# A change to a kernel

A Trainium2 kernel in raw Bass. Each change is traced through the code before it is run; then its result is given, and at the end why.

## The inputs

From the reference program:

~~~python
D_MODEL = 1024
BATCH = 1
SEQ = 512
DEPTH = 1
HEAD_DIM = 64
SSD_HEADS = 16
SSD_GROUPS = 2
SSD_STATE = 128
SSD_CONV = 4
SSD_CHUNK = 128
SSD_WIDTH = SSD_HEADS * HEAD_DIM
SSD_BC_WIDTH = SSD_GROUPS * SSD_STATE
SSD_XBC_WIDTH = SSD_WIDTH + 2 * SSD_BC_WIDTH
FOX_HEADS = 16
FOX_WIDTH = FOX_HEADS * HEAD_DIM
Q_BLOCK = 128
MIX_WIDTH = SSD_WIDTH + FOX_WIDTH
D_FF = 2816
FFN_CONV = 3
NORM_EPS = 1e-6
Z_END = SSD_WIDTH
XBC_END = Z_END + SSD_XBC_WIDTH
DT_END = XBC_END + SSD_HEADS
Q_END = DT_END + FOX_WIDTH
K_END = Q_END + FOX_WIDTH
V_END = K_END + FOX_WIDTH
IN_COLS = V_END + FOX_HEADS
PLE_DIM = 256
EPS = 1e-6
RET_HEADS = 4
RET_DK = 128
RET_DV = 128
RET_CHUNK = 128
SWA_HEADS = 8
SWA_KV_HEADS = 2
SWA_GROUP = SWA_HEADS // SWA_KV_HEADS
SWA_HD = 64
WINDOW = 128
N_GROUPS = 4
EXPERTS_PER_GROUP = 8
N_EXPERTS = N_GROUPS * EXPERTS_PER_GROUP
EXPERT_FF = 256
TOP_K = 2
RET_QK = RET_HEADS * RET_DK
RET_V = RET_HEADS * RET_DV
SWA_Q = SWA_HEADS * SWA_HD
def setup_inputs(seed=0):
    out = dict(first_inputs(seed))
    for name, value in second_inputs(seed + 1).items():
        if name != "x":
            out[name + "_2"] = value
    return out
def setup_inputs(seed=0):
    import zlib
    import numpy as np
    out = dict(_drawn_inputs(seed))
    spreads = {}
    factors = {'fox_q_norm_w': 6.348,
     'fox_k_norm_w': 5.681,
     'ffn_conv_b': 2.714,
     'mix_norm_g_2': 3.065,
     'ret_gn_g_2': 5.331,
     'ret_gn_b_2': 5.211,
     'q_norm_g_2': 8.0,
     'k_norm_g_2': 6.74,
     'attn_sinks_2': 115.165,
     'ffn_norm_g_2': 2.806,
     'b_router_group_2': 18.085,
     'b_router_expert_2': 6.475,
     'ple_gate_norm_g_2': 38.424,
     'ple_norm_g_2': 125.081}
    for name, (base, spread) in spreads.items():
        noise = np.random.default_rng([zlib.crc32(name.encode()), seed]).standard_normal(out[name].shape)
        drawn = base * np.exp(spread * noise) if base else spread * noise
        out[name] = jnp.asarray(drawn.astype(out[name].dtype))
    for name, factor in factors.items():
        out[name] = (out[name] * factor).astype(out[name].dtype)
    return out
~~~

## The kernel

This version passes the check below. Parts that the changes do not touch are left out, as marked.

~~~python
from contextlib import ExitStack
import numpy as np
import concourse.bass as bass
from concourse import mybir
F32 = mybir.dt.float32
F32R = mybir.dt.float32r
BF16 = mybir.dt.bfloat16
I32 = mybir.dt.int32
ALU = mybir.AluOpType
ACT = mybir.ActivationFunctionType
AX = mybir.AxisListType
P = 128
S = 512
T = S // P
D = 1024
DC = D // P
# ... lines 17 to 32 left out
RING = 8
# ... lines 34 to 63 left out
COLS = {}
# ... lines 65 to 74 left out
class Chain:
    def __init__(self, eng, sem):
        self.eng, self.sem, self.n = eng, sem, 0
    def mark(self, ins):
        self.n += 1
        ins.then_inc(self.sem, 1)
        return self.n
    def wait(self, n=None):
        self.eng.wait_ge(self.sem, self.n if n is None else n)
    def link(self, ins):
        self.mark(ins)
        self.wait()
def bass_two_blocks(nc, x, cst_d, rows_d, mats_d, bias_d, ident_d, identb_d, maskT_d, maskL_d, rb_d, tri_d,
                    pT_d, wstream, wexp, out):
    ctx = ExitStack()
    with ctx:
        def sem(name):
            return ctx.enter_context(nc.semaphore(name))
# ... lines 93 to 96 left out
        X = at("X", [P, T, D], F32, 0)
        raw = at("raw", [P, RING, 512], F32, 16)
        hi = at("hi", [P, RING, 512], F32R, 32)
        lo = at("lo", [P, RING, 512], F32R, 48)
# ... lines 101 to 182 left out
        gs = [at(f"gs{b}", [P, 4, S], F32, A + o) for b, o in enumerate((32, 48))]
# ... lines 184 to 192 left out
        XE = at("XE", [P, 2, D], F32, A + 16)
        ple = at("ple", [P, T, D], F32, A + 24)
# ... lines 195 to 217 left out
        HT4h = at("HT4h", [P, DC, S], F32R, A + 44.25)
        HT4l = at("HT4l", [P, DC, S], F32R, A + 60.25)
        xn4 = at("xn4", [P, T, D], F32, A + 76.25)
        YG = at("YG", [P, 8, D], F32, A + 92.25)
        prow = at("prow", [P, D], F32, A + 124.25)
        psg = at("psg", [P, T, 512], F32, A + 128.25)
# ... lines 224 to 226 left out
        ye_d = nc.dram_tensor("ye_d", [2 * S, D], F32, kind="Internal").ap()
        ps = ctx.enter_context(nc.psum_tensor("ps", [P, 8, 512], F32))
        def bset(s):
            return ps[:, 4 * s:4 * s + 4, :]
        x_loaded, misc_loaded = [sem(f"x_loaded{t}") for t in range(T)], sem("misc_loaded")
        raw_full = [sem(f"raw_full{i}") for i in range(RING)]
        hi_ready, lo_ready, unit_used = sem("hi_ready"), sem("lo_ready"), sem("unit_used")
        act_c, dve_c, pool_c = sem("act_c"), sem("dve_c"), sem("pool_c")
        n_ss, n_ms, n_rstd, n_xn, n_tr, n_hi, ht_lo = [sem(s) for s in "n_ss n_ms n_rstd n_xn n_tr n_hi ht_lo".split()]
        cvA, cvD, xbc_ready, z_done = [sem(s) for s in "cvA cvD xbc_ready z_done".split()]
        dtf_v, dtf_e, dtf_s, dtf_l, dtf_cs, dte_a, dte_d, tok_mm, tok_ready, ddg, dec_mm = [
            sem(s) for s in ("dtf_v dtf_e dtf_s dtf_l dtf_cs dte_a dte_d tok_mm tok_ready "
                             "ddg dec_mm").split()]
        xs_tr, xs_ready, cb_mm, cb_ready, xdw, st_mm, st_ready, dcy, sc_ready, yd_mm, yo_mm, y_done = [
            sem(s) for s in ("xs_tr xs_ready cb_mm cb_ready xdw st_mm st_ready dcy sc_ready yd_mm yo_mm "
                             "y_done").split()]
        mix_tr, mix_hi, mix_lo = [sem(s) for s in "mix_tr mix_hi mix_lo".split()]
        qkv_copied, qk_ss, qk_ln, qk_n, qk_tr = [
            sem(s) for s in "qkv_copied qk_ss qk_ln qk_n qk_tr".split()]
        fx_qk, fx_nm, fx_exp, fx_pn, fx_t, fx_pA, fx_pD, fx_pv, fx_hi, fx_lo = [
            sem(s) for s in "fx_qk fx_nm fx_exp fx_pn fx_t fx_pA fx_pD fx_pv fx_hi fx_lo".split()]
        x_res = sem("x_res")
        fc_st, fcb_full = sem("fc_st"), [sem(f"fcb_full{i}") for i in range(4)]
        cum_full = [sem(f"cum_full{i}") for i in range(5)]
        ys_ss, ys_ms, ys_rs, ys_n = [sem(s) for s in "ys_ss ys_ms ys_rs ys_n".split()]
        yo_done, qT_done, kT_done, etok, ff_c = [
            sem(s) for s in "yo_done qT_done kT_done etok ff_c".split()]
        ffA, ffD, ff_sg, ff_g, ff_hi, ff_lo = [sem(s) for s in "ffA ffD ff_sg ff_g ff_hi ff_lo".split()]
        b2c, mats_loaded, rq_x, rk_tr, kz_ready, ry_mm, yr_t, yr_hi, yr_lo = [
            sem(s) for s in ("b2c mats_loaded rq_x rk_tr kz_ready ry_mm yr_t "
                             "yr_hi yr_lo").split()]
        rvar, rpow, s_tr = [
            sem(s) for s in "rvar rpow s_tr".split()]
        sx_l = sem("sx_l")
        m_t, m_r, m_s, sbias_loaded = [
            sem(s) for s in "m_t m_r m_s sbias_loaded".split()]
        lg_sb, lg_tr, xg_st, mb_ready, rk_mm, map_ready, map_mm, sidx_ready, x_tr, xt_d, xe_zero, o_full, o_mm = [
            sem(s) for s in ("lg_sb lg_tr xg_st mb_ready rk_mm map_ready map_mm sidx_ready x_tr xt_d xe_zero o_full o_mm"
                             ).split()]
# ... lines 266 to 272 stand in the diff
        r_d, r_e, route_loaded, e_sg, p_loaded, p_hi, p_lo, ple_done, p_sg = [
            sem(s) for s in "r_d r_e route_loaded e_sg p_loaded p_hi p_lo ple_done p_sg".split()]
        prow_loaded, out_ready, out_stored = [sem(s) for s in "prow_loaded out_ready out_stored".split()]
        block_cm = nc.Block()
        block = block_cm.__enter__()
        def col(name, i=0, n=1):
            c0 = COLS[name][0] + i
            return cst[:, c0:c0 + n]
        def col_at(name, i):
            return col(name, i) if isinstance(i, int) else cst[:, bass.ds(COLS[name][0] + i, 1)]
        def act_split(act, u, n=1):
            for i in range(u, u + n):
# ... lines 285 to 289 left out
                if i >= FIRST["pg0"]:
                    act.activation(hi[:, i % RING, :], raw[:, i % RING, :], ACT.Identity,
                                   scale=col("nple", i % 8)).then_inc(hi_ready, 1)
                else:
                    act.activation(hi[:, i % RING, :], raw[:, i % RING, :], ACT.Copy).then_inc(hi_ready, 1)
        def dve_split(dve, u, n=1):
            for i in range(u, u + n):
                dve.wait_ge(hi_ready, nth_split(i) + 1)
                if i >= FIRST["pg0"]:
                    dve.scalar_tensor_tensor(lo[:, i % RING, :], raw[:, i % RING, :], col("nple", i % 8),
                                             hi[:, i % RING, :].bitcast(F32), ALU.mult, ALU.subtract).then_inc(lo_ready, 1)
                    continue
                dve.tensor_tensor(lo[:, i % RING, :], raw[:, i % RING, :], hi[:, i % RING, :].bitcast(F32),
                                  ALU.subtract).then_inc(lo_ready, 1)
        def mm3(pe, o, ah, al, bh, bl, start, stop):
            pe.matmul(o, al, bh, start=start, stop=False)
            pe.matmul(o, ah, bl, start=False, stop=False)
            return pe.matmul(o, ah, bh, start=False, stop=stop)
        def pe_tokens(pe, u, nk, s, Lh, Ll, k0=0, ready=None, first=True, last=True, free=None):
            for c in range(nk):
                if ready is not None:
# ... lines 311 to 313 left out
                for t in range(T):
                    if free is not None and c == 0 and free[1] + t + 1 > 0:
                        pe.wait_ge(free[0], free[1] + t + 1)
                    mm = mm3(pe, ps[:, 4 * s + t, :], Lh[:, k0 + c, t * P:(t + 1) * P], Ll[:, k0 + c, t * P:(t + 1) * P],
                             hi[:, w, :], lo[:, w, :], first and c == 0, last and c == nk - 1)
                mm.then_inc(unit_used, 1)
        def pe_tokens_last(pe, u, s, Lh, Ll, k0):
            for t in range(T):
                for c in range(4):
# ... lines 323 to 325 left out
                    mm = mm3(pe, ps[:, 4 * s + t, :], Lh[:, k0 + c, t * P:(t + 1) * P], Ll[:, k0 + c, t * P:(t + 1) * P],
                             hi[:, w, :], lo[:, w, :], False, c == 3)
                if t < T - 1:
                    mm.then_inc(tok_out, 1)
                else:
                    mm.then_inc(unit_used, 4)
        def pe_features(pe, u, nk, s, Rh, Rl, ready=None, slot=None, free=None):
            for c in range(nk):
                if ready is not None:
                    pe.wait_ge(ready[0], ready[1] + c + 1)
                pe.wait_ge(lo_ready, u + (c + 1))
                w = ((u if slot is None else slot) + c) % RING
                for j in range(4):
                    if free is not None and c == 0:
                        pe.wait_ge(free[0], free[1] + j + 1)
                    mm = mm3(pe, ps[:, 4 * s + j, :], hi[:, w, j * P:(j + 1) * P], lo[:, w, j * P:(j + 1) * P],
                             Rh[:, c, :], Rl[:, c, :], c == 0, c == nk - 1)
                mm.then_inc(unit_used, 1)
        def act_norm(act, n, xnb, wname, HTh=HTh, between=lambda: None):
            for t in range(T):
                if n == 0:
                    act.wait_ge(x_loaded[t], 16)
                else:
                    act.wait_ge(x_res, XRES(n, t))
                act.activation(xnb[:, t, :], X[:, t, :], ACT.Square, accum_out=small[:, t:t + 1]).then_inc(n_ss, 1)
# ... lines 351 to 353 left out
            for c in range(DC):
                act.wait_ge(n_tr, DC * n + c + 1)
                act.activation(HTh[:, c, :], ps[:, c, :], ACT.Identity,
                               scale=col(wname, c)).then_inc(n_hi, 1)
# ... lines 358 to 360 left out
        def norm_scale(dve, n, t, xnb):
            dve.wait_ge(n_rstd, T * n + t + 1)
            dve.tensor_scalar(xnb[:, t, :], X[:, t, :], small[:, 8 + t:9 + t], None, ALU.mult).then_inc(n_xn, 1)
        def norm_rest(dve, n, wname, HTh=HTh, HTl=HTl):
            for c in range(DC):
                dve.wait_ge(n_hi, DC * n + c + 1)
                dve.scalar_tensor_tensor(HTl[:, c, :], ps[:, c, :], col(wname, c), HTh[:, c, :].bitcast(F32),
                                         ALU.mult, ALU.subtract).then_inc(ht_lo, 1)
        def dve_norm(dve, n, xnb, wname, between):
            for t in range(T):
                norm_mean(dve, n, t)
                if t:
                    norm_scale(dve, n, t - 1, xnb)
# ... lines 374 to 376 left out
        def dve_add_norm(dve, n, xnb, wname, name, s_):
            for t in range(T):
                if t < T - 1:
                    dve.wait_ge(tok_out, 3 * (n - 1) + t + 1)
                else:
                    dve.wait_ge(unit_used, FIRST[name] + UNITS[name])
                dve.tensor_tensor(X[:, t, 512:1024], X[:, t, 512:1024], ps[:, 4 * s_ + t, :], ALU.add).then_inc(x_res, 1)
# ... lines 384 to 392 left out
        def pe_norm(pe, n, xnb, free):
            for s_, v_ in free:
                pe.wait_ge(s_, v_)
            for t in range(T):
                pe.wait_ge(n_xn, T * n + t + 1)
                for c in range(DC):
                    tr = pe.transpose(ps[:, c, t * P:(t + 1) * P], xnb[:, t, c * P:(c + 1) * P], ident[:, :])
                    if t == T - 1:
                        tr.then_inc(n_tr, 1)
        def XRES(n, t):
            return 8 * n - T + t + 1 if n < 4 else 8 * (n - 1) + 2 * (t + 1)
        FG = ((0, ((3, 0),)), (2, ((2, 0), (0, 384))), (0, ((1, 0),)))
        NG_ = len(FG)
        FOFF = (0, 128, 384, 768)
        PTB = ((4, 0), (5, 0), (6, 0), (5, 384))
# ... lines 408 to 410 left out
        SO = (0, 128, 384, 640)
        def PE_B2(pe):
# ... lines 413 to 421 left out
            for c in range(T - 1):
                for h in range(RH):
                    tr = pe.transpose(ps[:, c, h * P:(h + 1) * P], rkT[:, h, c * P:(c + 1) * P], ident[:, :])
                tr.then_inc(rk_tr, 1)
# ... lines 426 to 451 left out
            for h in range(RH):
                for t in range(T):
                    tr = pe.transpose(ps[:, 4 + h, t * P:(t + 1) * P], yR[:, t, h * P:(h + 1) * P], ident[:, :])
                tr.then_inc(mix_tr, 1)
            for i in range(4):
                pe.wait_ge(lo_ready, U["skv"] + i + 1)
                w = (U["skv"] + i) % RING
                for t in range(T):
                    if i == 0:
                        pe.wait_ge(b2c, 17 + t)
                    for k_ in range(2):
                        c = 2 * i + k_
                        cc = slice(256 * k_, 256 * k_ + 256)
# ... lines 465 to 479 left out
            for c in range(4):
                for t in range(T):
                    tr = pe.transpose(ps[:, c, t * P:(t + 1) * P], sq[:, t, c * P:(c + 1) * P], ident[:, :])
                tr.then_inc(s_tr, 1)
            gates0(5, 7)
            for g in range(SKV):
                pe.wait_ge(qT_done, DC + g + 1)
                for t in range(T):
                    tr = pe.transpose(ps[:, g, t * P:(t + 1) * P], kd[:, t, g, :], ident[:, :])
                tr.then_inc(s_tr, 1)
# ... lines 490 to 500 left out
            def values(h):
# ... lines 502 to 504 left out
                for i in range(T):
# ... lines 506 to 508 left out
                    c0 = SO[i] + (P if i else 0)
# ... lines 510 to 523 left out
            for h in range(SH):
# ... lines 525 to 529 left out
                for k_ in range(7):
                    tr = pe.transpose(ps[:, 2 + k_ // 4, (k_ % 4) * P:(k_ % 4 + 1) * P],
                                      sPb[:, h % 2, k_ * P:(k_ + 1) * P], ident[:, :])
                tr.then_inc(fx_t, 1)
# ... lines 534 to 554 left out
        def ACT_B2(act, w, ch):
            U = FIRST
            act_norm(act, 2, xn2, "nmix2")
            def copy(dst, src, name, func=ACT.Copy, after=()):
                def piece():
                    act.wait_ge(unit_used, FIRST[name] + UNITS[name])
                    for s_, v_ in after:
                        act.wait_ge(s_, v_)
# ... lines 563 to 573 left out
            for h in range(RH):
                act.wait_ge(yr_t, h + 1)
                act.activation(yrh[:, h, :], ryt[:, h, :], ACT.Copy).then_inc(yr_hi, 1)
# ... lines 577 to 590 left out
            def transposed(h):
# ... lines 592 to 594 left out
                act.activation(sPT[:, 0:512], ps[:, 2, :], ACT.Copy).then_inc(fx_pA, 1)
            def output(h):
                act.wait_ge(fx_pv, H1 // 2 + h + 1)
                r = slice(HD * (h % 2), HD * (h % 2) + HD)
                act.activation(ysh[r, h // 2, :], ps[r, 2, :], ACT.Copy).then_inc(fx_hi, 1)
# ... lines 600 to 618 left out
            for b in range(2):
                w.upto((U["so1"], U["mo0"])[b] + 4)
                for j in range(4):
                    act.wait_ge(m_t, 4 * b + j + 1)
                    act.activation(MTh[:, 4 * b + j, :], t1[:, j, :], ACT.Copy).then_inc(mix_hi, 1)
# ... lines 624 to 626 left out
        def DVE_B2(dve, w, ch):
# ... lines 628 to 713 left out
            for h in range(RH):
                dve.wait_ge(yr_hi, h + 1)
                dve.tensor_tensor(yrl[:, h, :], ryt[:, h, :], yrh[:, h, :].bitcast(F32), ALU.subtract).then_inc(yr_lo, 1)
# ... lines 717 to 753 left out
            def output(h):
                r = slice(HD * (h % 2), HD * (h % 2) + HD)
                dve.wait_ge(fx_hi, H1 // 2 + h + 1)
                dve.tensor_tensor(ysl[r, h // 2, :], ps[r, 2, :], ysh[r, h // 2, :].bitcast(F32),
                                  ALU.subtract).then_inc(fx_lo, 1)
# ... lines 759 to 770 left out
            def merge(b, then1, then2):
# ... lines 772 to 787 left out
                for j in range(4):
                    dve.wait_ge(mix_hi, 2 * DC + 4 * b + j + 1)
                    dve.tensor_tensor(MTl[:, 4 * b + j, :], t1[:, j, :], MTh[:, 4 * b + j, :].bitcast(F32),
                                      ALU.subtract).then_inc(mix_lo, 1)
                w.upto(then2)
            def residual2(name, s_, b):
                def make(t):
                    def piece():
                        dve.wait_ge(unit_used, FIRST[name] + UNITS[name])
                        dve.tensor_tensor(X[:, t, b * 512:(b + 1) * 512], X[:, t, b * 512:(b + 1) * 512],
                                          ps[:, 4 * s_ + t, :], ALU.add).then_inc(x_res, 1)
# ... lines 799 to 807 left out
            dve.tensor_tensor(pTl[:, :, :], pTf[:, :, :], pTh[:, :, :].bitcast(F32), ALU.subtract).then_inc(p_lo, 1)
            w.upto(U["ple0"] + 2)
            DVE_MOE(dve, w, ch)
        def POOL_B2(pool):
# ... lines 812 to 818 left out
            for i, (h0, n) in enumerate(((0, 8), (8, 2))):
                pool.wait_ge(qk_ss, 2 + i)
                pool.tensor_tensor(sst[:, 2, :, h0:h0 + n], sst[:, 1, :, h0:h0 + n],
                                   small[:, 48:49].unsqueeze(2).broadcast_to([P, T, n]), ALU.pow).then_inc(rpow, 1)
            POOL_MOE(pool)
        def PE_MOE(pe):
            U = FIRST
            pe_norm(pe, 3, xn3, [(x_res, 24)])
            for u in range(2):
                pe.wait_ge(lo_ready, U["wr"] + u + 1)
                w = (U["wr"] + u) % RING
                for j in range(4):
                    c = 4 * u + j
                    pe.wait_ge(ht_lo, 24 + c + 1)
                    mm = mm3(pe, ps[:, 0, :], hi[:, w, j * P:(j + 1) * P], lo[:, w, j * P:(j + 1) * P],
# ... lines 834 to 836 left out
            for t in range(T):
                tr = pe.transpose(ps[:, 1, t * 36:(t + 1) * 36], LgT[:, t * P:(t + 1) * P], ident[0:36, 0:36])
            tr.then_inc(lg_tr, 1)
            pe.wait_ge(ht_lo, 32)
# ... lines 841 to 857 left out
            def turn(n):
# ... lines 859 to 861 left out
                for c in range(DC):
                    tr = pe.transpose(ps[:, c // 4, c % 4 * P:(c % 4 + 1) * P], XE[:, n % 2, c * P:(c + 1) * P], ident[:, :])
                tr.then_inc(x_tr, 1)
# ... lines 865 to 897 left out
            for n in range(TILES):
# ... lines 899 to 906 left out
                for j in range(2):
                    tr = pe.transpose(ps[:, 4, j * P:(j + 1) * P], hid[:, j * P:(j + 1) * P], ident[:, :])
                tr.then_inc(e_tr, 1)
            down(TILES - 1)
            PE_PLE(pe)
        def expert_slot(n):
            return slots[ORDER[n] % 2] if ORDER[n] < MAIN else slotO
        def PE_PLE(pe):
            U = FIRST
# ... lines 916 to 934 stand in the diff
                    mm.then_inc(tok_out, 1)
            pe.wait_ge(x_res, 26)
            pe.wait_ge(ye_a, TILES)
# ... lines 938 to 950 stand in the diff
            act.activation(pTh[:, :, :], pTf[:, :, :], ACT.Copy).then_inc(p_hi, 1)
            w.upto(FIRST["ple0"] + 2)
            act_norm(act, 3, xn3, "nffn2")
            w.upto(MOE_AT)
            act.wait_ge(unit_used, FIRST["wr"] + 2)
            act.activation(XE[:, :, :].rearrange("p a (c n) -> p (a c) n", n=P), ident[:, :].unsqueeze(1).broadcast_to([P, 2 * DC, P]),
                           ACT.Copy, scale=0.0).then_inc(xe_zero, 1)
            act.wait_ge(r_d, 2)
# ... lines 959 to 961 left out
            for b in range(2):
                act.wait_ge(unit_used, FIRST[f"ple{b}"] + 2)
                for t in range(T):
                    act.activation(ple[:, t, b * 512:(b + 1) * 512], ps[:, 4 + t, :], ACT.Copy).then_inc(b2c, 1)
# ... lines 966 to 969 left out
            for t in range(T):
                for b in range(2):
                    act.activation(slotO[:, 0, 2 * t + b, :], ple[:, t, b * 512:(b + 1) * 512], ACT.Square,
                                   accum_out=small[:, 24 + 2 * t + b:25 + 2 * t + b]).then_inc(b2c, 1)
            for part in (slotO[:, 0, 8:12, :], slotO[:, 1, :, :]):
                part = part.rearrange("p c (a n) -> p (c a) n", n=P)
                ins = act.activation(part, ident[:, :].unsqueeze(1).broadcast_to([P, part.shape[1], P]), ACT.Copy, scale=0.0)
                ins.then_inc(b2c, 1)
            def store(n):
# ... lines 979 to 981 left out
                act.activation(Ye[:, n % 2, 0:512], ps[:, 6, :], ACT.Copy).then_inc(ye_a, 1)
# ... lines 983 to 992 left out
                    store(n - 1)
            w.n = FIRST["pg0"]
            w.upto(FIRST["pg0"] + 4)
            store(TILES - 1)
            w.upto(FIRST["pg0"] + 8)
            ACT_PLE(act, w)
        def ACT_PLE(act, w):
            U = FIRST
# ... lines 1001 to 1017 stand in the diff
                    if b:
                        act.wait_ge(tok_out, 9 + t + 1)
# ... lines 1020 to 1026 stand in the diff
            dve.wait_ge(unit_used, U["wr"] + 2)
            dve.tensor_copy(LgT[:, :], ps[0:36, 0, :]).then_inc(lg_sb, 1)
            dve.wait_ge(lg_tr, 1)
            dve.wait_ge(route_loaded, 32)
            L = R[:, 0, :, :]
            dve.tensor_tensor(L, ps[:, 1, 0:4 * 36].rearrange("p (t n) -> p t n", t=T),
                              rb[:, 0:36].unsqueeze(1).broadcast_to([P, T, 36]), ALU.add).then_inc(r_d, 1)
            dve.wait_ge(r_d, 1)
            def first_of(v, n, k0, idx0=36):
                m = R[:, k0, :, 0:1]
                oh = R[:, k0 + 1, :, 0:n]
                ch.link(dve.tensor_reduce(m, v, AX.X, ALU.max))
                ch.link(dve.tensor_tensor(oh, v, m.broadcast_to([P, T, n]), ALU.is_ge))
                ch.link(dve.tensor_tensor(oh, oh, rb[:, 36:36 + n].unsqueeze(1).broadcast_to([P, T, n]), ALU.mult))
                ch.link(dve.tensor_reduce(R[:, k0 + 2, :, 0:1], oh, AX.X, ALU.max))
# ... lines 1042 to 1044 left out
            dve.tensor_tensor(R[:, 1, :, 0:4], L[:, :, 0:4], gmax.broadcast_to([P, T, 4]), ALU.subtract).then_inc(r_d, 1)
# ... lines 1046 to 1049 left out
            ch.link(dve.tensor_reduce(E, R[:, 3, :, 0:32].rearrange("p t (g e) -> p t e g", g=NG), AX.X, ALU.add))
# ... lines 1051 to 1054 left out
            dve.tensor_tensor(R[:, 9, :, 0:1], m2, m1, ALU.subtract).then_inc(r_d, 1)
            dve.wait_ge(r_e, 1)
            ch.link(dve.tensor_reduce(R[:, 6, :, 0:1], R[:, 2, :, 0:4], AX.X, ALU.add))
# ... lines 1058 to 1063 left out
            for k_, o in enumerate((o1, o2)):
                for g in range(NG):
                    ins = dve.tensor_tensor(R[:, 20 + k_, :, 8 * g:8 * g + 8], o, g1[:, :, g:g + 1].broadcast_to([P, T, 8]),
# ... lines 1067 to 1079 left out
            ch.link(dve.tensor_reduce(ov.unsqueeze(2), ovq[:, :, :].rearrange("p q e -> p e q"), AX.X, ALU.add))
            ch.link(dve.tensor_tensor_scan(inc, one, ov, 0.0, ALU.mult, ALU.add))
            ch.link(dve.tensor_tensor(base, inc, ov, ALU.subtract))
            rk, bs, ex, qq, fl, sl = [rq_w[:, i, :, :].unsqueeze(3) for i in range(6)]
            both = [P, 2, T, NE]
            for dst, v in ((rk, rank.unsqueeze(1)), (bs, base.unsqueeze(1).unsqueeze(1)),
                           (ex, rb[:, 44:76].unsqueeze(1).unsqueeze(1))):
                ch.link(dve.tensor_tensor(R[:, 17:19, :, 0:NE], R[:, 20:22, :, 0:NE], v.broadcast_to(both), ALU.mult))
                ch.link(dve.tensor_reduce(dst, R[:, 17:19, :, 0:NE], AX.X, ALU.add))
# ... lines 1089 to 1093 left out
            ch.link(dve.tensor_reduce(pairs(3), rkq[:, :, :], AX.X, ALU.add))
            ch.link(dve.scalar_tensor_tensor(bs, bs, NE - 1.0, qq, ALU.add, ALU.add))
            ch.link(dve.tensor_tensor(bs, bs, ex, ALU.subtract))
# ... lines 1097 to 1112 left out
            ch.link(dve.tensor_reduce(eoc[:, :].unsqueeze(2), eow[:, :, :], AX.X, ALU.add))
# ... lines 1114 to 1135 left out
                if n:
                    dve.wait_ge(dn_mm, n * 2)
                dve.tensor_copy(hT[:, :], ps[:, 4, 0:EF]).then_inc(e_hT, 1)
                if n == 2:
                    dve.wait_ge(b2c, 56)
                    ch.link(dve.tensor_tensor(small[:, 32:36], small[:, 24:32:2], small[:, 25:32:2], ALU.add))
                    dve.tensor_scalar(small[:, 36:40], small[:, 32:36], 1.0 / D, EPS, ALU.mult, ALU.add).then_inc(ys_ms, 1)
            w.n = U["pg0"]
            w.upto(U["pg0"] + 4)
# ... lines 1145 to 1177 stand in the diff
            low(3)
            DVE_PLE(dve, w, ch)
        def DVE_PLE(dve, w, ch):
            U = FIRST
            w.upto(U["pg1"] + 8)
            dve.wait_ge(ys_rs, 1 + 1)
            dve.wait_ge(prow_loaded, 16)
            for t in range(T):
                dve.scalar_tensor_tensor(ple[:, t, :], ple[:, t, :], small[:, 40 + t:41 + t], prow[:, :],
# ... lines 1187 to 1197 stand in the diff
            pool.dma_start(rb[:, :], rb_d).then_inc(route_loaded, 16)
            pool.dma_start(tri[:, :, :], tri_d).then_inc(route_loaded, 16)
            pool_norm(pool, 3)
            for t in range(T):
                pool.wait_ge(n_xn, 3 * T + t + 1)
                pool.dma_start(xg_d[t * P:(t + 1) * P, :], xn3[:, t, :]).then_inc(xg_st, 16)
            pool.wait_ge(xe_zero, 1)
            pool.wait_ge(xg_st, 16 * T)
            pool.wait_ge(sidx_ready, 1)
# ... lines 1207 to 1210 left out
            def scatter(n):
                pool.wait_ge(ye_a, n + 1)
                pool.wait_ge(ye_b, n + 1)
                pool.indirect_dma_start(ye_d, bass.IndirectOffsetOnAxis(ap=sidx[:, 1, ORDER[n]:ORDER[n] + 1], axis=0),
# ... lines 1215 to 1245 left out
        def _(sp):
            for t in range(T):
                sp.dma_start(X[:, t, :], x[t * P:(t + 1) * P, :]).then_inc(x_loaded[t], 16)
            for c in range(RING):
                sp.dma_start(raw[:, c, :], wstream[c]).then_inc(raw_full[c], 16)
            def reload(u0, n=RING):
                for u in range(u0, u0 + n):
                    if u - RING >= MOE_AT:
                        sp.wait_ge(unit_used, u + 1 - RING)
                    else:
                        sp.wait_ge(lo_ready, u + 1 - RING)
                    sp.dma_start(raw[:, u % RING, :], wstream[u if u < MOE_AT else u - XU]).then_inc(raw_full[u % RING], 16)
            rounds = MOE_AT // RING
            with sp.Fori(1, rounds) as i:
                for c in range(RING):
                    sp.wait_ge(lo_ready, i * RING + (c + 1 - RING))
                    sp.dma_start(raw[:, c, :], wstream[bass.ds(i * RING + c, 1)].rearrange("a p n -> (a p) n")
# ... lines 1263 to 1265 left out
            def gate_up(j):
                if j == 0:
                    sp.wait_ge(m_s, 8)
                    sp.wait_ge(lo_ready, MOE_AT - PIECES)
                elif j == 1:
                    sp.wait_ge(unit_used, MOE_AT)
                    sp.wait_ge(xe_full[0], 16)
                for i in range(PIECES):
                    if j >= 2:
                        sp.wait_ge(unit_used, MOE_AT + (j - 2) * PIECES + i + 1)
                    sp.dma_start(slots[j % 2][:, :, 2 * i:2 * i + 2, :].rearrange("p e c n -> p e (c n)"),
                                 both[j][:, :, 1024 * i:1024 * i + 1024]).then_inc(raw_full[(j * PIECES + i) % RING], 16)
            def down(j):
                if j >= 2:
                    sp.wait_ge(dn_mm, 2 * ORDER.index(j - 2) + 2)
                sp.dma_start(slots[j % 2][:, :, 8:12, :].rearrange("p e c n -> p e (c n)"),
                             both[j][:, :, 4096:6144]).then_inc(dn_full[j % 2], 16)
            for j in range(0, MAIN, 2):
                gate_up(j)
                if j == 0:
                    down(j)
                gate_up(j + 1)
                if j:
                    down(j)
                down(j + 1)
            sp.wait_ge(unit_used, MOE_AT + XU)
# ... lines 1292 to 1298 stand in the diff
                sp.wait_ge(lo_ready, nth_split(u - RING) + 1)
# ... lines 1300 to 1309 stand in the diff
            pe.wait_ge(misc_loaded, 32)
            pe_norm(pe, 0, xn, [])
            pe_features(pe, U["xbc0"], 8, 0, HTh, HTl, ready=(ht_lo, 0), free=(ht_lo, 0))
            pe.wait_ge(ht_lo, 8)
            for u in range(2):
                pe.wait_ge(lo_ready, U["dtf"] + u + 1)
                w = (U["dtf"] + u) % RING
                for j in range(4):
                    c = 4 * u + j
                    mm = mm3(pe, ps[:, 4, :], hi[:, w, j * P:(j + 1) * P], lo[:, w, j * P:(j + 1) * P],
# ... lines 1320 to 1324 left out
            def stream(name, c0, c1, free=None):
                pe_tokens(pe, U[name] + c0, c1 - c0, 1, HTh, HTl, k0=c0, first=c0 == 0, last=c1 == 8, free=free)
            def turn_x(m):
# ... lines 1328 to 1333 left out
                for i in range(4):
# ... lines 1335 to 1338 left out
                    tr = pe.transpose(ps[:, m % 4, i * P:(i + 1) * P], xbcT[:, kk, t * P:(t + 1) * P], ident[:, :])
                tr.then_inc(xs_tr, 1)
# ... lines 1341 to 1359 left out
            def head(h):
                pe.wait_ge(sc_ready, h + 1)
                k_, i = h // 4, h % 4
                if i == 0:
                    pe.wait_ge(xdw, k_ + 1)
                    if k_:
                        pe.wait_ge(y_add, 2 * k_)
# ... lines 1367 to 1372 left out
            for i, r in enumerate((3, 2, 5)):
                for t in range(T):
                    tr = pe.transpose(ps[:, 7, (i * T + t) * 32:(i * T + t + 1) * 32], rows[0:32, r, t * P:(t + 1) * P],
                                      ident[0:32, 0:32])
            tr.then_inc(tok_mm, 1)
# ... lines 1378 to 1445 left out
            for c in range(DC):
                if c >= 4:
                    pe.wait_ge(mix_lo, c - 3)
                for t in range(T):
                    tr = pe.transpose(ps[:, c % 4, t * P:(t + 1) * P], Y1[:, t, c * P:(c + 1) * P], ident[:, :])
                tr.then_inc(mix_tr, 1)
# ... lines 1452 to 1456 left out
            for c in range(DC):
                for i, src in ((1, k), (0, q)):
# ... lines 1459 to 1462 left out
                    for t in range(T):
                        tr = pe.transpose(ps[:, 4 * i + c % 4, t * P:(t + 1) * P], src[:, t, c * P:(c + 1) * P],
                                          ident[:, :])
                    tr.then_inc(qk_tr, 1)
            def scores(p, g):
                bank, parts = FG[g]
# ... lines 1469 to 1485 left out
            def turned(h):
# ... lines 1487 to 1490 left out
                for i in range(T):
                    for j in range(i + 1):
                        bank, o = PTB[j]
                        tr = pe.transpose(ps[:, bank, o + (i - j) * P:o + (i - j + 1) * P],
                                          Pb[h % 4][:, FOFF[i] + j * P:FOFF[i] + (j + 1) * P], ident[:, :])
                tr.then_inc(fx_t, 1)
# ... lines 1497 to 1530 left out
            with pe.Fori(0, 5) as i:
                for s_ in range(2):
                    st_ = (1 + s_) % 2
                    pe.wait_ge(ffD, i * 8 + (4 * s_ + 1))
# ... lines 1535 to 1559 left out
        def _(act):
# ... lines 1561 to 1613 left out
            def tokens_x(m):
# ... lines 1615 to 1621 left out
                act.activation(dst, src, ACT.Copy).then_inc(xs_ready, 1)
# ... lines 1623 to 1673 left out
            def copy_qkv(b, t):
                def piece():
# ... lines 1676 to 1678 left out
                    act.activation((q, k, v)[b // 2][:, t, (b % 2) * 512:(b % 2 + 1) * 512], ps[:, 4 * ((b + 1) % 2) + t, :],
                                   ACT.Copy).then_inc(qkv_copied, 1)
# ... lines 1681 to 1696 left out
            def weights(p, g):
                for e in range(2):
                    act.wait_ge(fx_nm, 6 * p + 2 * g + e + 1)
                    k_ = 2 * (p % 2) + e
# ... lines 1701 to 1705 left out
            def transposed(h):
# ... lines 1707 to 1710 left out
                act.activation(PT[h % 2][:, 1024:1280], ps[:, 6, 0:256], ACT.Copy).then_inc(fx_pA, 1)
            def output(p):
                act.wait_ge(fx_pv, p + 1)
                act.activation(M1[:, p, :], ps[:, 7, :], ACT.Copy).then_inc(fx_hi, 1)
# ... lines 1715 to 1727 left out
            for c in range(DC):
# ... lines 1729 to 1732 left out
                act.activation(MIXh1[:, c, :], M1[:, c, :], ACT.Copy).then_inc(mix_hi, 1)
# ... lines 1734 to 1739 left out
            def split8(u0):
                for c in range(RING):
# ... lines 1742 to 1744 left out
                    act.activation(hi[:, sl, :], raw[:, sl, :], ACT.Copy).then_inc(hi_ready, 1)
# ... lines 1746 to 1750 left out
            def post_f(b, s_, pump):
# ... lines 1752 to 1760 left out
                for m in range(2):
# ... lines 1762 to 1766 left out
                    act.activation(dst, fg[:, m, :] if isinstance(b, int) else fg[:, m:m + 1, :], ACT.Copy).then_inc(ff_hi, 1)
# ... lines 1768 to 1787 left out
        def _(dve):
# ... lines 1789 to 1822 left out
            def gates_sums():
# ... lines 1824 to 1828 left out
                for c in range(T):
                    cc = slice(c * P, (c + 1) * P)
# ... lines 1831 to 2007 left out
            def logits(p, g):
                bank, parts = FG[g]
                if g == 0 and p >= 2:
                    dve.wait_ge(fx_t, 2 * p - 2)
                for e in range(2):
                    h, k_ = 2 * p + e, 2 * (p % 2) + e
# ... lines 2014 to 2022 left out
            def normalize(h):
                p, k_ = h // 2, h % 4
# ... lines 2025 to 2183 left out
def _columns(inputs):
    f = lambda n: np.asarray(inputs[n], np.float32)
    out = np.zeros((P, NCST), np.float32)
    def put(name, a):
        c0, n = COLS[name]
# ... lines 2189 to 2322 left out
~~~

## The check

Each version is built for the chip and then run in the instruction-level simulator with its race detector on. The run must end, and the outputs must be finite and agree with the reference within bounds. A version can fail by a data race, a semaphore race, a deadlock, NaN or inf, wrong values, a read of memory that it has not written, or a refusal by the build. The simulator fills memory that was never written with NaN and refuses most reads of bytes that still belong to an earlier tile. The race detector takes semaphore waits and drains, with what follows from them, as order. Queue order serves between TensorE's matmuls and transposes, except in the row-tile case below; on another engine it does not order a compute instruction's write after an earlier compute instruction's read, whatever the distance. It also counts as data races, when nothing orders them, two engines on one PSUM bank and 32-partition quadrant, reads included; two matmuls from different row tiles of one tiling mode into one bank and quadrant; and two Pool instructions in which different Q7 cores both read or both write the same 16 partitions, the cores being counted from each operand's start partition. A wait on an engine's compute instruction covers its earlier compute instructions. Most reads of SBUF or PSUM bytes last written under another tensor's name are refused, padding included.

## Change 1, to the kernel above

~~~diff
--- before.py
+++ after.py
@@ -266,7 +266,7 @@
         e_h, e_tr, e_hT, dn_mm, ye_a, ye_b, pool_y, xw_ready = [
             sem(s) for s in "e_h e_tr e_hT dn_mm ye_a ye_b pool_y xw_ready".split()]
         y_add = sem("y_add")
-        tok_out = sem("tok_out")
+        tok_out, yg_first = sem("tok_out"), sem("yg_first")
         xe_full = [sem(f"xe_full{i}") for i in range(2)]
         ye_st = [sem(f"ye_st{i}") for i in range(2)]
         dn_full = [sem(f"dn_full{i}") for i in range(2)]
@@ -916,19 +916,21 @@
             def turn(t):
                 pe.wait_ge(n_xn, 4 * T + t + 1)
                 if t >= 2:
-                    pe.wait_ge(ht_lo, 32 + t - 1)
+                    pe.wait_ge(ht_lo, 32 + t)
                 for c in range(DC):
                     tr = pe.transpose(ps[:, 4 + t % 2 * 2 + c // 4, c % 4 * P:(c % 4 + 1) * P], xn4[:, t, c * P:(c + 1) * P],
                                       ident[:, :])
-                tr.then_inc(n_tr, 1)
-            def gate(b, t, c0, c1):
+                    if c == DC - 1 or (t == 0 and c == 3):
+                        tr.then_inc(n_tr, 1)
+            def gate(b, t, c0, c1, n0=0, n1=512, bank=None):
+                bank = 4 * b + t if bank is None else bank
                 for c in range(c0, c1):
                     u = U[f"pg{b}"] + c
                     if t == 0:
                         pe.wait_ge(lo_ready, nth_split(u) + 1)
                     tt = slice(t * P, (t + 1) * P)
-                    mm = mm3(pe, ps[:, 4 * b + t, :], HT4h[:, c, tt], HT4l[:, c, tt], hi[:, u % RING, :], lo[:, u % RING, :],
-                             c == 0, c == DC - 1)
+                    mm = mm3(pe, ps[:, bank, n0:n1], HT4h[:, c, tt], HT4l[:, c, tt], hi[:, u % RING, n0:n1],
+                             lo[:, u % RING, n0:n1], c == 0, c == DC - 1)
                     if b == 0 and t == T - 1:
                         mm.then_inc(unit_used, 1)
                 if b and c1 == DC:
@@ -938,13 +940,18 @@
             pe.wait_ge(ye_b, TILES)
             turn(0)
             for t in range(T):
-                pe.wait_ge(ht_lo, 32 + t + 1)
+                pe.wait_ge(ht_lo, 33 if t == 0 else 32 + t + 2)
                 gate(0, t, 0, 4)
                 if t + 1 < T:
                     turn(t + 1)
+                if t == 0:
+                    pe.wait_ge(ht_lo, 34)
                 gate(0, t, 4, 8)
-            for t in range(T):
+            for t in range(T - 1):
                 gate(1, t, 0, 8)
+            gate(1, T - 1, 0, 8, 0, 256)
+            pe.wait_ge(p_sg, T)
+            gate(1, T - 1, 0, 8, 256, 512, T - 1)
         def ACT_MOE(act, w, ch):
             act.wait_ge(x_res, 17)
             act.wait_ge(p_loaded, 16)
@@ -1001,17 +1008,19 @@
             def square(t):
                 act.wait_ge(x_res, XRES(4, t))
                 act.activation(xn4[:, t, :], X[:, t, :], ACT.Square, accum_out=small[:, t:t + 1]).then_inc(n_ss, 1)
-            def high(t):
-                act.wait_ge(n_tr, 4 * DC + t + 1)
-                b = 4 + t % 2 * 2
-                act.activation(HT4h[:, :, t * P:(t + 1) * P], ps[:, b:b + 2, :].rearrange("p b (c r) -> p (b c) r", c=4),
-                               ACT.Copy).then_inc(n_hi, 1)
+            def high(t, half=None):
+                b, h0, h1 = 4 + t % 2 * 2, half or 0, 2 if half is None else half + 1
+                act.wait_ge(n_tr, 4 * DC + (t + 2 if half is None else half + 1))
+                act.activation(HT4h[:, 4 * h0:4 * h1, t * P:(t + 1) * P],
+                               ps[:, b + h0:b + h1, :].rearrange("p b (c r) -> p (b c) r", c=4), ACT.Copy).then_inc(n_hi, 1)
             square(0)
+            high(0, 0)
+            high(0, 1)
             square(1)
-            for t in range(T):
+            for t in range(1, T):
                 high(t)
-                if t + 2 < T:
-                    square(t + 2)
+                if t + 1 < T:
+                    square(t + 1)
             w.upto(U["pg1"] + 8)
             for b in range(2):
                 for t in range(T):
@@ -1020,7 +1029,12 @@
                         act.wait_ge(out_ready, t + 1)
                     else:
                         act.wait_ge(unit_used, U["pg0"] + 8)
-                    act.activation(psg[:, t, :], ps[:, 4 * b + t, :], ACT.Sigmoid).then_inc(p_sg, 1)
+                    if (b, t) == (1, T - 1):
+                        act.activation(psg[:, t, 0:256], ps[:, 4 * b + t, 0:256], ACT.Sigmoid).then_inc(p_sg, 1)
+                        act.wait_ge(tok_out, 9 + T + 1)
+                        act.activation(psg[:, t, 256:512], ps[:, T - 1, 256:512], ACT.Sigmoid).then_inc(p_sg, 1)
+                    else:
+                        act.activation(psg[:, t, :], ps[:, 4 * b + t, :], ACT.Sigmoid).then_inc(p_sg, 1)
         def DVE_MOE(dve, w, ch):
             U = FIRST
             dve_add_norm(dve, 3, xn3, "nffn2", "mo1", 1)
@@ -1145,33 +1159,37 @@
             store(TILES - 1)
             w.upto(U["pg0"] + 8)
             def expert_sum(t, k_):
-                dve.wait_ge(x_loaded[t], 32)
+                if (t, k_) == (0, 0):
+                    dve.wait_ge(yg_first, 16)
+                else:
+                    dve.wait_ge(x_loaded[t], 32)
                 if k_:
                     dve.wait_ge(x_res, 24 + 2 * t + 1)
                 dve.scalar_tensor_tensor(X[:, t, :], YG[:, k_ * T + t, :], Wt[:, t, 2 + k_:3 + k_], X[:, t, :],
                                          ALU.mult, ALU.add).then_inc(x_res, 1)
-            def low(t):
-                dve.wait_ge(n_hi, 4 * DC + t + 1)
-                b = 4 + t % 2 * 2
+            def low(t, half=None):
+                b, h0, h1 = 4 + t % 2 * 2, half or 0, 2 if half is None else half + 1
+                dve.wait_ge(n_hi, 4 * DC + (t + 2 if half is None else half + 1))
                 tt = slice(t * P, (t + 1) * P)
-                dve.tensor_tensor(HT4l[:, :, tt], ps[:, b:b + 2, :].rearrange("p b (c r) -> p (b c) r", c=4),
-                                  HT4h[:, :, tt].bitcast(F32), ALU.subtract).then_inc(ht_lo, 1)
+                dve.tensor_tensor(HT4l[:, 4 * h0:4 * h1, tt], ps[:, b + h0:b + h1, :].rearrange("p b (c r) -> p (b c) r", c=4),
+                                  HT4h[:, 4 * h0:4 * h1, tt].bitcast(F32), ALU.subtract).then_inc(ht_lo, 1)
             expert_sum(0, 0)
             expert_sum(0, 1)
             expert_sum(1, 0)
-            expert_sum(1, 1)
             norm_mean(dve, 4, 0)
             norm_scale(dve, 4, 0, xn4)
+            expert_sum(1, 1)
+            low(0, 0)
+            low(0, 1)
             expert_sum(2, 0)
-            low(0)
             norm_mean(dve, 4, 1)
+            norm_scale(dve, 4, 1, xn4)
             expert_sum(2, 1)
-            norm_scale(dve, 4, 1, xn4)
+            low(1)
             expert_sum(3, 0)
-            low(1)
             norm_mean(dve, 4, 2)
+            norm_scale(dve, 4, 2, xn4)
             expert_sum(3, 1)
-            norm_scale(dve, 4, 2, xn4)
             low(2)
             norm_mean(dve, 4, 3)
             norm_scale(dve, 4, 3, xn4)
@@ -1187,11 +1205,12 @@
                                          ALU.mult, ALU.mult).then_inc(ple_done, 1)
             for b in range(2):
                 for t in range(T):
-                    cc = slice(b * 512, (b + 1) * 512)
-                    dve.wait_ge(p_sg, 4 * b + t + 1)
-                    dve.wait_ge(ple_done, T)
-                    ch.link(dve.tensor_tensor(ple[:, t, cc], ple[:, t, cc], psg[:, t, :], ALU.mult))
-                    dve.tensor_tensor(X[:, t, cc], X[:, t, cc], ple[:, t, cc], ALU.add).then_inc(out_ready, 1)
+                    for i, (n0, n1) in enumerate(((0, 256), (256, 512)) if (b, t) == (1, T - 1) else ((0, 512),)):
+                        cc = slice(b * 512 + n0, b * 512 + n1)
+                        dve.wait_ge(p_sg, 4 * b + t + i + 1)
+                        dve.wait_ge(ple_done, T)
+                        ch.link(dve.tensor_tensor(ple[:, t, cc], ple[:, t, cc], psg[:, t, n0:n1], ALU.mult))
+                        dve.tensor_tensor(X[:, t, cc], X[:, t, cc], ple[:, t, cc], ALU.add).then_inc(out_ready, 1)
         def POOL_MOE(pool):
             pool.wait_ge(m_s, 8)
             pool.dma_start(pTf[:, :, :], pT_d).then_inc(p_loaded, 16)
@@ -1292,7 +1311,9 @@
             reload(FIRST["pg0"], RING)
             for i in range(2):
                 sp.wait_ge(ye_st[i], 16 * (TILES // 2))
-            for t in range(T):
+            for k_, s_ in ((0, yg_first), (1, x_loaded[0])):
+                sp.dma_start(YG[:, T * k_, :], ye_d[S * k_:S * k_ + P, :]).then_inc(s_, 16)
+            for t in range(1, T):
                 sp.dma_start(YG[:, :, :].rearrange("p (k t) d -> p k t d", k=2)[:, :, t, :],
                              ye_d.rearrange("(k t p) d -> p k t d", k=2, t=T)[:, :, t, :]).then_inc(x_loaded[t], 16)
             for u in range(FIRST["pg1"], NU):
@@ -1300,10 +1321,11 @@
                 sp.dma_start(raw[:, u % RING, :], wstream[u - XU]).then_inc(raw_full[u % RING], 16)
             for b in range(2):
                 for t in range(T):
-                    sp.wait_ge(out_ready, 4 * b + t + 1)
-                    sp.dma_start(out[t * P:(t + 1) * P, b * 512:(b + 1) * 512], X[:, t, b * 512:(b + 1) * 512]
-                                 ).then_inc(out_stored, 16)
-            sp.wait_ge(out_stored, 16 * 2 * T)
+                    for i, (n0, n1) in enumerate(((0, 256), (256, 512)) if (b, t) == (1, T - 1) else ((0, 512),)):
+                        cc = slice(b * 512 + n0, b * 512 + n1)
+                        sp.wait_ge(out_ready, 4 * b + t + i + 1)
+                        sp.dma_start(out[t * P:(t + 1) * P, cc], X[:, t, cc]).then_inc(out_stored, 16)
+            sp.wait_ge(out_stored, 16 * (2 * T + 1))
         @block.tensor
         def _(pe):
             U = FIRST
~~~

### Trace

1. The diff, in its order:
 - A semaphore `yg_first` is added.
 - PE `turn`: the `ht_lo` wait goes from 31+t to 32+t, and turn(0) increments `n_tr` twice, at c=3 and c=7.
 - PE `gate` gains a column range n0:n1 and a `bank`.
 - The PE loop waits on new `ht_lo` values, and gate(1,3) becomes two halves: bank 7 columns 0:256, then bank 3 columns 256:512 after `p_sg`.
 - ACT `high` gains halves for t=0, and the squares move.
 - The last ACT sigmoid is halved.
 - DVE: `expert_sum(0,0)` waits on `yg_first`, `low` gains halves, and the sequence is reordered.
 - The last DVE output is halved.
 - SP: the t=0 load of YG becomes two DMAs, and the last store becomes two.

2. Is `n_tr` counted alike on both sides? It stands at 4*DC = 32 after the earlier norms. turn(0) gives 33 after c=3 and 34 after c=7, and turns 1, 2 and 3 give 35, 36 and 37. `high(0,0)` waits for 4*DC+0+1 = 33, `high(0,1)` for 34, and `high(t)` for 32+t+2 = 35, 36, 37. These agree.

3. `n_hi` likewise: high gives 33, 34, 35, 36, 37. low waits for 33, 34, then 32+t+2 = 35, 36, 37. `ht_lo` becomes 33, 34, 35, 36, 37 in turn. PE waits for 33 before chunks 0..3 of t=0, for 34 before chunks 4..7, and for 32+t+2 = 35, 36, 37 at t = 1, 2, 3. The gate therefore never reads a chunk of HT4h or HT4l that has not been written. high(0,0) writes `HT4h[:, 0:4, 0:128]` and high(0,1) writes 4:8, disjoint from what PE reads after 33.

4. Can the halves collide in PSUM? turn(0) puts c=0..3 in bank 4 and c=4..7 in bank 5. ACT reads bank 4 (b+h0 = 4) while PE may write bank 5. Then ACT may read bank 5 while DVE reads bank 4. The Trainium skill's PSUM page bars two engines in the same bank and quadrant, and these banks differ. DVE reaches bank 5 only at `n_hi` 34, after ACT's read of it. turn(1) uses banks 6 and 7. turn(2) reuses 4 and 5 after `ht_lo` 34, which is low(0,1), the last reader. turn(3) reuses 6 and 7 after 35, which is low(1). The old value 31+t would be one short under the new counting; the new value fits.

5. Shapes of the halves: `half or 0` gives h0=0 for None and for 0, and h0=1 for 1; h1 is 2, 1, 2. The PSUM slice [P,1,512] rearranges to [P,4,128] and matches HT4h[:, 4*h0:4*h1, tt] of four chunks. A full call gives eight chunks. Legal, with fp32 reads of PSUM.

6. Does the new order leave a cycle? DVE runs sums (0,0), (0,1), (1,0), so `x_res` is 25, 26, 27. norm_mean(0) needs square(0), which waits for XRES(4,0) = 26: met. norm_scale(0) gives `n_xn` 17, and PE turns 0. DVE sum (1,1) gives 28. ACT does both halves of high(0), then square(1), which needs 28: met without low. low(0,0) and low(0,1) follow from high(0). Sum (2,0) gives 29, norm_mean(1) follows square(1), and norm_scale(1) gives `n_xn` 18. turn(1) needs only that, after gate(0,0,0,4). Sum (2,1) gives 30, and low(1) needs high(1), hence turn(1): available.
 - Then ACT square(2) needs 30: met. Sum (3,0) gives 31, norm_mean(2) and norm_scale(2) follow, and sum (3,1) gives 32. low(2) needs turn(2), which PE reaches after `ht_lo` 35 (low(1), done) and `n_xn` 19.
 - ACT square(3) needs 32 and stands after high(2): met. norm_mean(3), norm_scale(3), then low(3) through turn(3), which follows the wait for 36 = low(2). No instruction waits on a later one.

7. Do the moved accesses lose an order? expert_sum(1,1) still waits for `x_res` 27 before rewriting X[:,1,:], and expert_sum(2,1) for 29. norm_scale(1) reads X[:,1,:] after a chain that starts at `x_res` 28, through ACT's square, `n_ss`, `n_ms` and `n_rstd`. It overwrites xn4[:,1,:] after that same square wrote it. ACT's first write of HT4h follows `n_tr` 33, which covers PE's earlier instructions and, through `n_xn`, DVE's and ACT's earlier ones. That closes the region's reuse. The body of norm_mean is left out, but its sequence of t is unchanged.

8. YG: the SP loads YG[:,0,:] from ye_d rows 0..127 on `yg_first`, and YG[:,4,:] from rows 512..639 on `x_loaded[0]`. The old pattern put k*512 + t*128 + p in slot k*4+t, so for t=0 these are the same rows. expert_sum(0,0) reads slot 0 after `yg_first` 16. expert_sum(0,1) reads slot 4 after `x_loaded[0]` reaches 16+16 = 32. Each pending load has its own semaphore, and both stand behind the two `ye_st` waits. About 155 semaphores appear in the declarations, below the 256 on the core, of which some are reserved.

9. The last gate. gate(1,0..2) gives `tok_out` 10, 11, 12; the first half of gate(1,3) gives 13 because c1 == DC; the second gives 14. ACT waits for 9+3+1 = 13, then 9+T+1 = 14. Bank 7 was last read by low(3), covered by PE's `ht_lo` 37. Is bank 3 free when the second half writes it? It held gate(0,3), whose only reader here is ACT's sigmoid at (0,3), the fourth `p_sg` increment. `pe.wait_ge(p_sg, T)` waits for exactly that. The c==0 matmul starts the group, so old bits in bank 3 do not matter, and no other group is open there. ACT then reads bank 7 while PE writes bank 3: different banks.

10. Could that PE wait hang? ACT reaches sigmoid (0,3) after the pg1 splits and `unit_used` pg0+8. The latter comes from gate(0,3), ahead on PE. The b=0 sigmoids wait on no `out_ready`. The pg1 splits need gate(0,3) only, so there is no cycle.

11. Tail counts. `p_sg`: 4, then 5, 6, 7, then 8 and 9. DVE waits for 4*b+t+i+1 = 8 and 9. `out_ready` ends 8, 9, and SP waits for 8 and 9. ACT's reuse of psg[:,3,:] waits for `out_ready` 4, which covers both halves. The second DVE half touches X columns 768:1024, while the SP store in flight reads 512:768: disjoint. Stores number 7+2 = 9, and SP waits for 16*(2*4+1) = 144.

12. The code that loads `prow` is left out; nothing printed ties it to the renumbered counters. The riskiest new access is the write of bank 3 columns 256:512, and `pe.wait_ge(p_sg, T)` closes it. The other delicate place, the reuse of banks 4 and 5, is closed by `pe.wait_ge(ht_lo, 32 + t)`. No failure is found, so the version is expected to pass.

Verdict before the run: it passes the check (chance of passing: 93 in 100).

### Result

The version passed the check. It also gave the right result on a Trainium2 chip.

## Why change 1 passed

A near version failed with a data race:

~~~text
PsumBankConflict: PSUM bank conflict (core 0): Activation READ(ps) and the earlier PE WRITE(ps) both use PSUM bank 7, partitions 0-31, and nothing orders them: the earlier instruction is PE instruction #6523 and engine Activation is only synchronized with PE instructions through #6503.
Prior Instruction I-7333 :  PE Matmult out=[dt.float32@ps_set+3840:[[4096, 128], [1, 256]]] in=[dt.float32r@lo_52_set+3328:[[4096, 128], [1, 256]], dt.float32r@HT4h_178_set+3456:[[4096, 128], [1, 128]]] start_tensor_calc=False stop_tensor_calc=False tile_size=(128, 128) tile_position=(0, 0) 
[cut]
~~~

From that version to this one:

~~~diff
--- before.py
+++ after.py
@@ -923,5 +923,6 @@
                     if c == DC - 1 or (t == 0 and c == 3):
                         tr.then_inc(n_tr, 1)
-            def gate(b, t, c0, c1, n0=0, n1=512):
+            def gate(b, t, c0, c1, n0=0, n1=512, bank=None):
+                bank = 4 * b + t if bank is None else bank
                 for c in range(c0, c1):
                     u = U[f"pg{b}"] + c
@@ -929,5 +930,5 @@
                         pe.wait_ge(lo_ready, nth_split(u) + 1)
                     tt = slice(t * P, (t + 1) * P)
-                    mm = mm3(pe, ps[:, 4 * b + t, n0:n1], HT4h[:, c, tt], HT4l[:, c, tt], hi[:, u % RING, n0:n1],
+                    mm = mm3(pe, ps[:, bank, n0:n1], HT4h[:, c, tt], HT4l[:, c, tt], hi[:, u % RING, n0:n1],
                              lo[:, u % RING, n0:n1], c == 0, c == DC - 1)
                     if b == 0 and t == T - 1:
@@ -950,5 +951,6 @@
                 gate(1, t, 0, 8)
             gate(1, T - 1, 0, 8, 0, 256)
-            gate(1, T - 1, 0, 8, 256, 512)
+            pe.wait_ge(p_sg, T)
+            gate(1, T - 1, 0, 8, 256, 512, T - 1)
         def ACT_MOE(act, w, ch):
             act.wait_ge(x_res, 17)
@@ -1031,5 +1033,5 @@
                         act.activation(psg[:, t, 0:256], ps[:, 4 * b + t, 0:256], ACT.Sigmoid).then_inc(p_sg, 1)
                         act.wait_ge(tok_out, 9 + T + 1)
-                        act.activation(psg[:, t, 256:512], ps[:, 4 * b + t, 256:512], ACT.Sigmoid).then_inc(p_sg, 1)
+                        act.activation(psg[:, t, 256:512], ps[:, T - 1, 256:512], ACT.Sigmoid).then_inc(p_sg, 1)
                     else:
                         act.activation(psg[:, t, :], ps[:, 4 * b + t, :], ACT.Sigmoid).then_inc(p_sg, 1)
~~~

The most fragile place is the split of the last gate. After its first half reaches `tok_out` 13, ACT reads bank 7 columns 0:256 while PE starts the second half. With both halves in bank 7, as in the near version, the columns differ but the bank does not. The check and the skill's PSUM page both bar two engines from one bank and quadrant unordered, reads included.

The near version wrote the second half into `ps[:, 4 * b + t, n0:n1]`, bank 7 again. The message shows that PE write: offset 3840 = 7*512 + 256, with `lo` slot 6 and `HT4h` chunk 6, so it is the second matmul of c=6. That is the 20th of the half, and 6503 + 20 = 6523: ACT was ordered only through #6503, the end of the first half. The ACT read is likely the sigmoid of columns 0:256, as the message gives no ACT pattern.

Here `gate(1, T - 1, 0, 8, 256, 512, T - 1)` writes bank 3, and ACT reads it there through `ps[:, T - 1, 256:512]` after `tok_out` 14. Bank 3's earlier content is gate(0,3). Its sigmoid is the fourth `p_sg` increment, and `pe.wait_ge(p_sg, T)` waits for it. That wait also keeps PE's write off ACT's read of bank 3; its absence was not run.

The trace in hindsight. The forecast was right. Step 9 decided it: bank 7 for the first half, bank 3 for the second, freed by `p_sg` 4. The recounted values of `n_tr`, `n_hi`, `ht_lo`, `x_res`, `tok_out`, `p_sg`, `out_ready` and the 144 of `out_stored` hold.

Step 10 is false in "The pg1 splits need gate(0,3) only": they also read `raw`, whose loads SP issues after `sp.wait_ge(lo_ready, nth_split(u - RING) + 1)`. Those needs lie ahead of PE's new wait, so its finding of no cycle stands.

Steps 6 and 7 rest on the left-out body of `norm_mean`, and step 10 on left-out waits of the splits. The pass settles these for the simulator run, and the chip gave the right result.

To carry over. When a matmul output is split so that another engine reads the first half while TensorE writes the second, check that the halves lie in different PSUM banks or different 32-partition quadrants, and that a wait covers the last reader of the bank taken over.
